# A change to a kernel

A Trainium2 kernel in raw Bass for eight cores. Each change is traced through the code before it is run; then its result is given, and at the end why.

## The inputs

From the reference program:

~~~python
D_MODEL = 1024
BATCH = 8
SEQ = 4096
DEPTH = 2
N_EVEN = (DEPTH + 1) // 2
N_ODD = DEPTH // 2
D_A = D_MODEL // 2
CONV_WIDTH = 31
CONV_PAD = CONV_WIDTH // 2
N_POOL = 4
POOL_WINDOWS = (2, 4, 8, 16)
D_B = D_MODEL // 2
G_POOL = D_B // N_POOL
N_FOURIER = 4
D_C = D_MODEL // 2
H_C = D_C // N_FOURIER
N_SGU = 4
D_D = D_MODEL // 2
H_D = D_D // N_SGU
CHUNK = 128
D_IN_EVEN = 2 * D_A + D_B
D_IN_ODD = D_C + 2 * D_D
D_MIX = D_A + D_B
D_FF = ((8 * D_MODEL // 3 + 255) // 256) * 256
EPS = 1e-6
kernel_name = "hybrid_conv_pool_fourier_sgu_encoder"
def setup_inputs(seed: int = 0) -> dict:
    key = jax.random.key(seed)
    ks = jax.random.split(key, 24)
    f32 = jnp.float32
    nrm = lambda k, shape, scale: jax.random.normal(k, shape, f32) * scale
    return {
        'x': jax.random.normal(ks[0], (BATCH, SEQ, D_MODEL), f32),
        'mix_norm_g': 1.0 + nrm(ks[1], (DEPTH, D_MODEL), 0.02),
        'ffn_norm_g': 1.0 + nrm(ks[2], (DEPTH, D_MODEL), 0.02),
        'ev_w_in': nrm(ks[3], (N_EVEN, D_MODEL, D_IN_EVEN), D_MODEL ** -0.5),
        'ev_conv_w': nrm(ks[4], (N_EVEN, CONV_WIDTH, D_A), CONV_WIDTH ** -0.5),
        'ev_conv_b': nrm(ks[5], (N_EVEN, D_A), 0.02),
        'ev_ln_g': 1.0 + nrm(ks[6], (N_EVEN, D_A), 0.02),
        'ev_ln_b': nrm(ks[7], (N_EVEN, D_A), 0.02),
        'ev_pool_w': nrm(ks[8], (N_EVEN, N_POOL, G_POOL, G_POOL), G_POOL ** -0.5),
        'ev_pool_scale': 1.0 + nrm(ks[9], (N_EVEN, N_POOL, G_POOL), 0.02),
        'ev_w_out': nrm(ks[10], (N_EVEN, D_MIX, D_MODEL), D_MIX ** -0.5),
        'od_w_in': nrm(ks[11], (N_ODD, D_MODEL, D_IN_ODD), D_MODEL ** -0.5),
        'od_fourier_w': nrm(ks[12], (N_ODD, N_FOURIER, H_C, H_C), H_C ** -0.5),
        'od_v_ln_g': 1.0 + nrm(ks[13], (N_ODD, N_SGU, H_D), 0.02),
        'od_v_ln_b': nrm(ks[14], (N_ODD, N_SGU, H_D), 0.02),
        'od_spatial_w': nrm(ks[15], (N_ODD, N_SGU, CHUNK, CHUNK), CHUNK ** -0.5),
        'od_spatial_b': 1.0 + nrm(ks[16], (N_ODD, N_SGU, CHUNK), 0.02),
        'od_w_out': nrm(ks[17], (N_ODD, D_MIX, D_MODEL), D_MIX ** -0.5),
        'ffn_w_gate': nrm(ks[18], (DEPTH, D_MODEL, D_FF), D_MODEL ** -0.5),
        'ffn_w_up': nrm(ks[19], (DEPTH, D_MODEL, D_FF), D_MODEL ** -0.5),
        'ffn_w_down': nrm(ks[20], (DEPTH, D_FF, D_MODEL), D_FF ** -0.5),
        'final_norm_g': 1.0 + nrm(ks[21], (D_MODEL,), 0.02),
    }
~~~

## The kernel

This version passes the check below. Parts that the changes do not touch are left out, as marked.

~~~python
import numpy as np
from contextlib import ExitStack
import concourse.bass as bass
import concourse.mybir as mybir
from concourse.bass_utils import run_bass_kernel_spmd
F32 = mybir.dt.float32
BF16 = mybir.dt.bfloat16
AF = mybir.ActivationFunctionType
ALU = mybir.AluOpType
S = 4096
D = 1024
DFF = 2816
NT = S // 128
NJ = DFF // 128
EPS = 1e-6
KB = 1024
NSLOT = 4
# ... lines 18 to 22 left out
    def to(self, *key):
        self.n += self.step
        self.count[key] = self.n
        return self.sem, self.step
    def at(self, *key):
        return self.sem, (self.step if self.known is None else self.known[key])
# ... lines 29 to 33 left out
    def wait_ge(self, *events):
        for sem, n in events:
            if n and self.passed.get(id(sem), 0) < n:
                self.engine.wait_ge(sem, n)
                self.passed[id(sem)] = n
# ... lines 39 to 90 left out
def program(nc, known):
# ... lines 92 to 97 left out
    wst = nc.dram_tensor("wst", [2, NJ, 128, 8, 512], BF16, kind="Internal").ap()
    parked = nc.dram_tensor("parked", [2, 128, 7, D], BF16, kind="Internal").ap()
# ... lines 100 to 111 left out
    pe, act, dve, pool, sp = [Queue(e) for e in (nc.tensor, nc.scalar, nc.vector, nc.gpsimd, nc.sync)]
# ... lines 113 to 165 left out
    wgu = [tile("wgu", 168 * KB, [NSLOT, 4, 4, 128], BF16), tile("wgu", 152 * KB, [NSLOT, 4, 4, 128], BF16)]
# ... lines 167 to 214 left out
    cast_st, sums_st, wsl_ld = landing("cast_st", 2), landing("sums_st", NSLOT), landing("wsl_ld", 3)
    park_st, park_ld = landing("park_st"), landing("park_ld")
    wo_ld, wgu_ld, wd_ld = landing("wo_ld", 4), landing("wgu_ld", NSLOT), landing("wd_ld", 4)
# ... lines 218 to 221 left out
    warmed, gain, prod, trp, utp, gv, pqm, cvm, wfm, lnt, opm, gu, dn = [signal(n) for n in (
        "warmed", "gain", "prod", "trp", "utp", "gv", "pqm", "cvm", "wfm", "lnt", "opm", "gu", "dn")]
    cm, um, vm, svm, setm, f1m, fxm, fgm = [signal(n) for n in ("cm", "um", "vm", "svm", "setm", "f1m", "fxm", "fgm")]
# ... lines 225 to 227 left out
    init, scaled, wsum, hsum, summed, hT_dve, umul, pooled, wgen, gscaled, wfv, bn, aggr, lnm, added, mul = [signal(n) for n in (
        "init", "scaled", "wsum", "hsum", "summed", "hT_dve", "umul", "pooled", "wgen", "gscaled", "wfv", "bn", "aggr", "lnm", "added", "mul")]
# ... lines 230 to 317 left out
    def op_at(c, j, lag):
        return [8 * (c + 1) + n for n in range(8) if c < 3 and
                min(NJ, max(0, (5 * n // 2 + 1 if c else 3 + 2 * n) + lag)) == j]
# ... lines 321 to 338 left out
    def tensor_engine():
# ... lines 340 to 385 left out
        def conv(i, blk):
# ... lines 387 to 396 left out
            last.then_inc(*cvm.to(i, blk))
# ... lines 398 to 412 left out
        def out_proj(l, t, part=None):
# ... lines 414 to 417 left out
            for nh in range(2):
                for kk in order if part is None else order[4 * part:4 * part + 4]:
# ... lines 420 to 422 left out
                    elif l == 0:
                        pe.wait_ge(lns.at(t // 2))
                    elif kk >= 4:
# ... lines 426 to 431 left out
        def gate_up(l, c, j, h):
            n = c * NJ + j
            t0 = c * 8 + h * 4
            for w in range(2):
                b = take(1, ("gu", l, n, h, w), (mul if w else silu).at(l, n, h))
                pe.wait_ge(wgu_ld[n % NSLOT].at(l, n), *[hT(l, t) for t in range(t0, t0 + 4)])
                for kk in range(8):
                    last = mm(ps[:, b, :], lhsT=wgu[l][:, n % NSLOT, BLOCK[w][kk // 4], kk % 4, :], rhs=BIG[:, t0:t0 + 4, kk, :],
                              start=kk == 0, stop=kk == 7)
                last.then_inc(*gu.to(l, n, h, w))
# ... lines 442 to 448 left out
        def product(l, c, j, name):
# ... lines 450 to 456 left out
            elif name == "P2":
                bank(4, ("X", l, n), summed.at(l, n, "gate 0"))
            elif name == "P7":
                bank(2 + j % 2, ("Z", l, n), summed.at(l, n, "gate 1"))
            elif name == "P6":
                pe.wait_ge(copied.at(l, n, "P1"))
            elif name == "P5":
                pe.wait_ge(copied.at(l, n, "P1 + P6"))
            elif name == "P3":
# ... lines 466 to 475 left out
        def sevenths(l, c):
            for j in range(NJ):
# ... lines 478 to 480 left out
                for t in op_at(c, j, 1):
# ... lines 482 to 486 left out
                for t in op_at(c, j, 1):
# ... lines 488 to 507 left out
        def feed_forward(l):
            for c in range(4):
# ... lines 510 to 514 left out
                for j, h in slices(c):
                    if c == 0 and h == 0 and j < 4:
                        if j < 3:
                            to_channels((l, 5 + j), hb_op(l, 5 + j), hT(l, 5 + j))
                        elif l == 0:
# ... lines 520 to 524 left out
                    if h == 1:
                        for t in op_at(c, j, 1):
# ... lines 527 to 672 left out
        def twiddles(h, groups):
            for n in groups:
# ... lines 675 to 681 left out
                last.then_inc(*fgm.to(h, n))
# ... lines 683 to 689 left out
        for i in range(NT):
# ... lines 691 to 694 left out
            elif i < 16:
# ... lines 696 to 727 left out
    def scalar_engine():
# ... lines 729 to 767 left out
        def conv_out(i, blk):
            act.wait_ge(cvm.at(i, blk))
# ... lines 770 to 793 left out
        def square_op(l, t):
            act.wait_ge(added.at(l, "op", t))
            if 4 <= t < 8:
                act.wait_ge(trp.at(l, t - 4))
            elif t >= 9 and t % 8 > 0:
                act.wait_ge(op_spill.at(l, t - 1))
            elif t >= 16 and l == 0:
                act.wait_ge(mix_st[0].at(t - 10))
            square((l, t), hb_op(l, t), row(l, "op", t))
        def square_ff(l, t):
# ... lines 804 to 806 left out
            elif t % 8 == 1 and t < 24:
                act.wait_ge(hT_dve.at(l, t + 14))
            elif l == 0:
# ... lines 810 to 820 left out
        def sevenths(l, c):
            for j in range(NJ + 1):
                n = c * NJ + j
                if j:
                    copy_out(l, c, j - 1, "P1 + P6 + P5", fourth[l, c][:], mul.at(l, n - 2, 1))
                if j < NJ:
                    copy_out(l, c, j, "P1", first[l, c][j % 2][:],
                             *([mul.at(l, n - 2, 0)] if j > 1 else [mul.at(l, n - 1 - j, 1), sums_st[3].at(l, NJ - 3)]))
                    if j == 0:
                        square_ff(l, c * 8 - 1)
                    silu_of(l, c, j, 0)
                    copy_out(l, c, j, "P1 + P6", second[l, c][j % 2][:],
                             mul.at(l, n - 2, 1) if j > 1 else
                             (park_st.at(l), prod.at(l, 2 * NJ - 1, "P4"), opm.at(l, NT - 1, None, 1))[c - 1])
                if j:
                    silu_of(l, c, j - 1, 1)
                for t in op_at(c, j, 1) if j < NJ else []:
                    square_op(l, t)
        def store_sums(l, n):
            w, s = wgu[l][:, n % NSLOT], n % NSLOT
            act.wait_ge(wsum.at(l, n, "T4"))
            nc.scalar.dma_start(out=wst[l, n][:, 4:8].rearrange("p a n -> p (a n)"),
                                in_=w.rearrange("p a k q -> p (a k q)")).then_inc(*sums_st[s].to(l, n))
        def feed_forward(l):
            for c in range(4):
                if c:
                    sevenths(l, c)
                for j, h in slices(c) if c == 0 else []:
                    n = c * NJ + j
                    if c == 0 and h == 0 and j < 3:
                        channels_out((l, 5 + j), 5 + j)
                    if h and j:
                        store_sums(l, n - 1)
                    act.wait_ge(gu.at(l, n, h, 0), *tmp_free(l, n, h))
                    activation(out=tmp[:], in_=ps[:, bank_of["gu", l, n, h, 0], :],
# ... lines 856 to 864 stand in the diff
                                    ln_norm(4 + m)
                                if j == 2 * m + 5:
                                    ln_norm(8 + m)
                if c == 0:
                    store_sums(l, NJ - 1)
                for i in range(8):
                    if l == 0 and c == 0:
                        ln_silu(LN_LATE[i])
                    if i < 7 or (l, c) == (0, 3):
                        square_ff(l, c * 8 + i)
        before = {}
        prior = None
        for l in range(2):
            for c in range(4):
                for j, h in slices(c):
                    before[l, c * NJ + j, h] = prior
                    prior = (l, c * NJ + j, h)
        def tmp_free(l, n, h):
            return [mul.at(*before[l, n, h])] if before[l, n, h] else []
        act.wait_ge(init.at("silw"))
        activation(out=silw[:, 0:2], in_=silw[:, 0:2], func=AF.Sigmoid)
        square_in(0)
        square_in(1)
        channels_out(("in", 0), 0)
        square_in(2)
        square_in(3)
        gate_half(0, 0)
        gate_half(1, 0)
        channels_out(("in", 2), 2)
        gate_half(2, 0)
        square_in(4)
        gate_half(3, 0)
# ... lines 897 to 949 left out
        for i in range(8):
            if i in (2, 4, 6):
                channels_out((0, i - 2), i - 2)
            square_op(0, i)
# ... lines 954 to 989 left out
        def twiddled(h, n):
            act.wait_ge(fgm.at(h, n))
# ... lines 992 to 1006 left out
        for i in range(NT):
# ... lines 1008 to 1011 left out
            elif i < 16:
# ... lines 1013 to 1035 left out
        for i in range(8):
            if 2 <= i < 7:
                channels_out((1, i - 2), i - 2)
            square_op(1, i)
# ... lines 1040 to 1048 left out
    def vector_engine():
        tt, stt, copy = nc.vector.tensor_tensor, nc.vector.scalar_tensor_tensor, nc.vector.tensor_copy
# ... lines 1051 to 1080 left out
        def pool_unit(f, sl, g, step):
# ... lines 1082 to 1087 left out
            if step == 0:
# ... lines 1089 to 1104 left out
                elif sl == 1:
# ... lines 1106 to 1119 left out
            elif step <= g:
# ... lines 1121 to 1125 left out
            else:
# ... lines 1127 to 1130 left out
                if at_edge:
# ... lines 1132 to 1135 left out
                    tt(out=sub[:, 0:n], in0=sub[:, 0:n], in1=BIG[:, top + e0:top + e1, 4 * hi + g, qe],
                       op=ALU.subtract).then_inc(*pooled.to(f, sl, g, "edge"))
                    dve.wait_ge(pooled.now())
                stt(out=BIG[:, top + half:top + 16, 4 + g, q0:q0 + 64], in0=a[:, 0:16 - half, 1:65], scalar=1.0 / w,
                    in1=X(half, 16, q0, q0 + 64), op0=ALU.mult,
                    op1=ALU.subtract).then_inc(*pooled.to(f, sl, g, "mean"))
                stt(out=BIG[:, top:top + half, 4 + g, q0:q0 + 64], in0=a[:, 16 - half:16, 0:64], scalar=1.0 / w,
                    in1=X(0, half, q0, q0 + 64), op0=ALU.mult,
                    op1=ALU.subtract).then_inc(*pooled.to(f, sl, g, "mean 0"))
# ... lines 1145 to 1156 left out
        def weights(i):
            if i == 0:
                dve.wait_ge(wsh_ld.at(), conv_ld.at(), hT_in(28), hT_in(29))
            elif i == 2:
                dve.wait_ge(pqm.at(7, 3))
            elif i >= 4:
                dve.wait_ge(cvm.at(i - 4, 1))
# ... lines 1164 to 1166 left out
        def ln_stat(n, part=None):
            t0, t1 = LN_GROUPS[n]
            r = n % 2
            ta, tb = (t0, t1) if part is None else (t0 + 2 * part, t0 + 2 * part + 2)
            dve.wait_ge(cvo.at(15, t0 // 16))
            if n in LN_BEFORE:
                dve.wait_ge(lroot.at(LN_BEFORE[n]), lnm.at(LN_BEFORE[n]))
            for t in range(ta, tb):
                dve.wait_ge(aggr.now())
                nc.vector.bn_stats(out=bst[:, t - t0, :], in_=z[t // 16][:, t % 16, :]).then_inc(*bn.to(t))
            dve.wait_ge(bn.now())
            for t in range(ta, tb):
                nc.vector.bn_aggr(out=mv[:, r, t - t0, :], in_=bst[:, t - t0, :]).then_inc(*aggr.to(n, t))
        def ln_shift(n):
            t0, t1 = LN_GROUPS[n]
            r, m = n % 2, t1 - t0
            dve.wait_ge(lroot.at(n))
            stt(out=rs[:, r, 1, 0:m], in0=mv[:, r, 0:m, 0], scalar=-1.0, in1=rs[:, r, 0, 0:m], op0=ALU.mult,
                op1=ALU.mult).then_inc(*lnm.to(n))
        def fold_out(g):
            dve.wait_ge(wfm.at(g, 1))
            copy(out=wo[0][:, 4 + g, 512:1024], in_=ps[:, bank_of["wf", g] + 1, :]).then_inc(*wfv.to(g))
        def gain_scaled(i, t, o):
            dve.wait_ge(gbc_ld.at(i))
            ts(out=o, in0=t[:], scalar1=RD, scalar2=None, op0=ALU.mult).then_inc(*gscaled.to(i))
        def add_op(l, t):
            b = bank_of["op", l, t]
            x = row(l, "op", t)
            dve.wait_ge(row_ld(l, "op", t), opm.at(l, t, 1 if l == 0 and t < 2 else None, 1))
            tt(out=x, in0=x, in1=flat(b), op=ALU.add).then_inc(*added.to(l, "op", t))
        def scale_op(l, t):
            g = gbc1[:] if l == 0 and t < 8 else flat(6)
            scale((l, t), hb_op(l, t), row(l, "op", t), g, gscaled.at("up" if l == 0 and t >= 8 else 1 + 2 * l))
        def add_ff(l, t):
            b = bank_of["dn", l, t]
            x = row(l, "ff", t)
            dve.wait_ge(row_ld(l, "ff", t), dn.at(l, t, 1))
            tt(out=x, in0=x, in1=flat(b), op=ALU.add).then_inc(*added.to(l, "ff", t))
        def scale_ff(l, t):
            if l == 0:
# ... lines 1207 to 1222 stand in the diff
            dve.wait_ge(*[hT(l, t) for t in range(8 * c, 8 * c + 8)])
            dve.wait_ge(gu.at(l, NJ - 1, 1, 1) if c == 1 else prod.at(l, c * NJ - 1, "P4"))
            tt(out=s[0], in0=part(1, 0), in1=part(1, 1), op=ALU.add).then_inc(*hsum.to(l, c, 0))
            tt(out=s[2], in0=part(0, 0), in1=part(1, 0), op=ALU.subtract).then_inc(*hsum.to(l, c, 2))
            dve.wait_ge(hsum.at(l, c, 0))
            tt(out=s[1], in0=s[0], in1=part(0, 0), op=ALU.subtract).then_inc(*hsum.to(l, c, 1))
            dve.wait_ge(hsum.at(l, c, 1))
            tt(out=s[3], in0=part(0, 1), in1=s[1], op=ALU.subtract).then_inc(*hsum.to(l, c, 3))
        def add_half(l, t, nh):
            x = row(l, "op", t)[:, nh * 512:(nh + 1) * 512]
            dve.wait_ge(row_ld(l, "op", t), opm.at(l, t, None, nh))
            tt(out=x, in0=x, in1=ps[:, bank_of["op", l, t, nh], :], op=ALU.add).then_inc(*added.to(l, "op", t, nh))
            added.count[l, "op", t] = added.n
        def gate_or_up(l, c, j, name, o, ready, b):
            n = c * NJ + j
            dve.wait_ge(copied.at(l, n, ready), prod.at(l, n, b))
            tt(out=o, in0=o, in1=ps[:, bank_of["X" if b == "P2" else "Z", l, n], :],
               op=ALU.add).then_inc(*summed.to(l, n, name))
        def sevenths(l, c):
            for j in range(NJ + 1):
                n = c * NJ + j
                if j:
                    gate_or_up(l, c, j - 1, "up 1", fourth[l, c][:], "P1 + P6 + P5", "P7")
                if j < NJ:
                    gate_or_up(l, c, j, "gate 0", first[l, c][j % 2][:], "P1", "P2")
                    if j == 0:
                        scale_ff(l, c * 8 - 1)
                    for t in op_at(c, j, 1):
                        add_half(l, t, 0)
                if j:
                    dve.wait_ge(silu.at(l, n - 1, 0), prod.at(l, n - 1, "P3"))
                    tt(out=gT[:, j - 1, 0:512], in0=first[l, c][(j - 1) % 2][:], in1=ps[:, bank_of["Y", l, n - 1], :],
                       op=ALU.mult).then_inc(*mul.to(l, n - 1, 0))
                    gate_or_up(l, c, j - 1, "gate 1", second[l, c][(j - 1) % 2][:], "P1 + P6", "P4")
                for t in op_at(c, j, 1) if j < NJ else []:
# ... lines 1258 to 1262 left out
                if j < NJ:
                    for t in op_at(c, j, 5):
                        turn_op(l, t)
                    for t in op_at(c, j, 2):
                        scale_op(l, t)
                if l == 0 and c == 3 and 2 <= j < 18:
                    turn_h(j - 2)
        def feed_forward(l):
            units = list(UNITS)
            def pool_next(n):
                for _ in range(n):
                    if units:
                        pool_unit(1, *units.pop(0))
            for c in range(4):
                if c:
                    sevenths(l, c)
                for j, h in slices(c) if c == 0 else []:
                    n = c * NJ + j
                    if c == 0 and h == 0 and j == 0:
                        scale_op(l, 7)
                    if c == 0 and h == 0 and j == 3 and l == 0:
                        dve.wait_ge(gscaled.at(1), *gain_after[0])
                        copy(out=flat(6), in_=gbc1[:]).then_inc(*gscaled.to("up"))
                    if c == 0 and l == 0 and j < 16:
                        dve.wait_ge(lno.at(j))
                    if c == 0 and l == 1 and 4 <= j < 12:
                        dve.wait_ge(row_st(1, "op", (7, 1, 2, 3)[(j - 4) // 2]))
                    dve.wait_ge(silu.at(l, n, h), gu.at(l, n, h, 1))
                    tt(out=gT[:, j, h * 512:(h + 1) * 512], in0=tmp[:], in1=ps[:, bank_of["gu", l, n, h, 1], :],
                       op=ALU.mult).then_inc(*mul.to(l, n, h))
                    if h == 0:
                        if l == 0 and c == 0 and j >= 11:
                            pool_next(1)
# ... lines 1296 to 1324 stand in the diff
                    turn_op(l, t)
                if c < 3:
                    activation_sums(l, c + 1)
                for i in range(8):
                    t = c * 8 + i
                    if l == 1 and t == NT - 1:
                        break
                    add_ff(l, t)
                    if i < 7 or c == 3:
                        scale_ff(l, t)
        memset(silw[:], 0.0).then_inc(*init.to("silw"))
        memset(warm[:], 0.0).then_inc(*init.to("warm"))
        memset(ones32[:], RD).then_inc(*init.to("ones32"))
        memset(onesr[:], 1.0).then_inc(*init.to("onesr"))
        scale_in(0)
        scale_in(1)
        channels_out(("in", 1), 1)
        scale_in(2)
        scale_in(3)
        channels_out(("in", 3), 3)
        value_half(0, 0)
        value_half(1, 0)
        scale_in(4)
        value_half(2, 0)
        value_half(3, 0)
        scale_in(5)
        value_half(4, 0)
        channels_out(("in", 5), 5)
        for t in range(4):
            value_half(t, 1)
        scale_in(6)
        value_half(4, 1)
# ... lines 1357 to 1394 left out
        ln_stat(0)
        ln_shift(0)
        ln_stat(1)
        ln_shift(1)
        ln_stat(2)
        ln_shift(2)
        ln_stat(3)
        for i in range(8):
            add_op(0, i)
            if i in (3, 5):
                channels_out((0, i - 2), i - 2)
            if i:
                scale_op(0, i - 1)
            if i == 0:
                ln_shift(3)
# ... lines 1410 to 1423 left out
        def v_norm(t):
            tg, ti = divmod(t, 4)
            dve.wait_ge(vroot.at(t))
            for h in range(4):
                v = vt[:, t % 8, h * 128:(h + 1) * 128]
                last = ts(out=v, in0=v, scalar1=mvo[:, tg % 2, ti, h, 0:1], scalar2=rso[:, tg % 2, ti, h:h + 1],
                          op0=ALU.subtract, op1=ALU.mult)
# ... lines 1431 to 1451 left out
        def twiddled(h, n):
            dve.wait_ge(fgm.at(h, n))
# ... lines 1454 to 1493 left out
        for i in range(8):
            add_op(1, i)
            if i:
                scale_op(1, i - 1)
# ... lines 1498 to 1505 left out
        for nh in range(2):
            o = x[:, nh * 512:(nh + 1) * 512]
            stt(out=o, in0=o, scalar=ssb[:, 0, :], in1=gfin[:, nh * 512:(nh + 1) * 512], op0=ALU.mult,
                op1=ALU.mult).then_inc(*scaled.to("last", nh))
    def gpsimd_engine():
        tt, dma = nc.gpsimd.tensor_tensor, nc.gpsimd.dma_start
        def inverse_root(key):
            s = ssb[:, key[1] % 8, :]
            pool.wait_ge(squares.at(*key), consts.at("epsd"))
            tt(out=s, in0=s, in1=epsd[:], op=ALU.add).then_inc(*sumeps.to(*key))
            pool.wait_ge(sumeps.at(*key))
            tt(out=s, in0=s, in1=cst2[:, 0, 0:1], op=ALU.pow).then_inc(*root.to(*key))
        def load_w(w, h):
            c0 = 256 * h
            dma(out=w_ev[:, w, :, c0:c0 + 256],
                in_=T["ev_w_in"][w].rearrange("k p n -> p k n")[:, :, c0:c0 + 256]).then_inc(*w_ld[2 * w + h].to("ev"))
        def load_x(t):
            dma(out=x_row(t), in_=T["x"][t]).then_inc(*x_sem(t).to(t))
        def load_w_out(l):
            for i in (4, 6, 0, 2):
                o, i_ = halves(wo[l][:, i:i + 2, :].rearrange("p k n -> p (k n)"),
                               T[("ev_w_out", "od_w_out")[l]][i:i + 2].rearrange("k b p n -> (k b) p n"))
                dma(out=o, in_=i_).then_inc(*wo_ld[i // 2].to(l))
        def ln_root(n):
            t0, t1 = LN_GROUPS[n]
            o, m = rs[:, n % 2, 0, 0:t1 - t0], t1 - t0
            pool.wait_ge(aggr.at(n, t1 - 1))
            if n in LN_BEFORE:
                pool.wait_ge(lno.at(LN_GROUPS[LN_BEFORE[n]][1] - 1))
            tt(out=o, in0=mv[:, n % 2, 0:m, 1], in1=cst2[:, 1, 0:m], op=ALU.add).then_inc(*lsum.to(n))
            pool.wait_ge(lsum.at(n))
            tt(out=o, in0=o, in1=cst2[:, 0, 0:m], op=ALU.pow).then_inc(*lroot.to(n))
# ... lines 1538 to 1557 stand in the diff
                pool.wait_ge(*[sums_st[m % NSLOT].at(l, m) for m in range(NJ - NSLOT, NJ)])
            else:
                pool.wait_ge(prod.at(l, n - 3, "P4"))
            if s == 2:
                pool.wait_ge((park_st.at(l), prod.at(l, 2 * NJ - 1, "P4"), opm.at(l, NT - 1, None, 1))[c - 1])
            dma(out=wsl[l, c][s][:].rearrange("p a k q -> p (a k q)"),
                in_=wst[l, n % NJ][:, 1:8].rearrange("p a n -> p (a n)")).then_inc(*wsl_ld[s].to(l, n))
        def fetch_down(l, j):
            if l == 0 and j >= 6:
                pool.wait_ge(lno.at(16 + j - 6))
            elif l == 0:
                pool.wait_ge(pooled.at("done", 1))
            elif 10 <= j < 18:
                pool.wait_ge(vnp.at(NT - 1))
            else:
                pool.wait_ge(fgm.at(3, 7))
            o, i = halves(wd[:, j, :], T["ffn_wd"][l, j])
            dma(out=o, in_=i).then_inc(*wd_ld[wd_group(l, j)].to(l))
        def feed_forward(l):
            for c in range(4):
# ... lines 1578 to 1595 stand in the diff
                if l == 0 and c == 3:
                    pool.wait_ge(prod.at(0, 4 * NJ - 1, "P4"), mul.at(0, 4 * NJ - 1, 1), opm.at(0, NT - 1, None, 1),
                                 hT_dve.at("mix", 15))
                    for i in range(3):
                        dma(out=w_od[:, i, :, :],
                            in_=T["od_w_in"][i].rearrange("k p n -> p k n")).then_inc(*w_ld[2 * i].to("od"))
                for t in range(c * 8, c * 8 + 8):
                    if l == 0 or t < NT - 1:
                        inverse_root(("mix" if l == 0 else "fin", t))
                    if l == 0 and c:
                        cast(1, t - 8)
                    if c == 0 and t == 6:
                        fetch_sums(l, NJ + 1)
        nc.gpsimd.memset(cst2[:, 0, :], -0.5).then_inc(*consts.to("power"))
        nc.gpsimd.memset(cst2[:, 1, :], float(EPS)).then_inc(*consts.to("eps"))
        nc.gpsimd.memset(epsd[:], float(D * EPS)).then_inc(*consts.to("epsd"))
        dma(out=ident[:], in_=T["ident"]).then_inc(*ident_ld.to())
        for t in range(1, 4):
            load_x(t)
        load_w(WG, 0)
        inverse_root(("in", 0))
        load_w(WA, 0)
        inverse_root(("in", 1))
        load_x(4)
        inverse_root(("in", 2))
        load_w(WG, 1)
        inverse_root(("in", 3))
        load_x(5)
        load_w(WA, 1)
        load_x(6)
        load_x(7)
        load_w(WP, 0)
        load_w(WP, 1)
        for t in range(4, 12):
            inverse_root(("in", t))
        for t in range(7, NT):
            if t + 5 < NT:
                inverse_root(("in", t + 5))
            cast(0, t - 8)
            if t == 9:
                o, i = halves(wsh[:].rearrange("p a b -> p (a b)"), T["ev_conv"])
                dma(out=o, in_=i).then_inc(*wsh_ld.to())
            if t == 12:
                dma(out=maskf[:], in_=T["mask"]).then_inc(*conv_ld.to())
                dma(out=brow[0:1, :], in_=T["ev_conv_b"]).then_inc(*conv_ld.to())
                dma(out=pwT[:], in_=T["ev_pool_wT"]).then_inc(*conv_ld.to())
                pool.wait_ge(gain.at())
                for v in (0, 272):
                    nc.gpsimd.memset(UT[:, :, :, v:v + 16], 0.0).then_inc(*pads.to())
        pool.wait_ge(pooled.at("done", 0), umul.at(NT - 1))
        load_w_out(0)
        for n in range(4):
# ... lines 1648 to 1656 stand in the diff
            dma(out=o, in_=T[n]).then_inc(*four_ld.to())
        for o, n in ((swT[:], "od_spatial_wT"), (sel8[0:8, :], "sel8"), (sb8[0:8, :], "od_spatial_b"),
                     (blT[0:8, :], "od_vln_b")):
            dma(out=o, in_=T[n]).then_inc(*gate_ld.to())
        def v_root(t):
            tg, ti = divmod(t, 4)
            o = rso[:, tg % 2, ti]
            pool.wait_ge(vag.at(t))
            tt(out=o, in0=mvo[:, tg % 2, ti, :, 1], in1=cst2[:, 1, 0:4], op=ALU.add).then_inc(*vsum.to(t))
            pool.wait_ge(vsum.at(t))
            tt(out=o, in0=o, in1=cst2[:, 0, 0:4], op=ALU.pow).then_inc(*vroot.to(t))
        def v_gain(t):
            pool.wait_ge(vno.at(t), vln_ld.at())
            if t >= 6:
                pool.wait_ge(svm.at(t - 6))
            tt(out=vn[:, t % 6, :], in0=vt[:, t % 8, :], in1=vln[:], op=ALU.mult).then_inc(*vnp.to(t))
        pool.wait_ge(mix_st[0].at(NT - 2), mix_st[1].at(NT - 1))
        for i in range(NT):
            if i in (16, 18):
                o, i_ = halves(gcs[:, (i - 16) // 2].rearrange("p a b -> p (a b)"), T["gcs"][(i - 16) // 2])
                dma(out=o, in_=i_).then_inc(*gcs_ld.to())
            if i >= 1:
                v_root(i - 1)
            if i >= 3:
                v_gain(i - 3)
        v_root(NT - 1)
        for t in range(NT - 3, NT):
            v_gain(t)
        pool.wait_ge(um.at(7, 3), vm.at(NT - 1))
        load_w_out(1)
        for j in range(10, 18):
# ... lines 1688 to 1696 stand in the diff
        tt(out=s0, in0=s0, in1=epsd[:], op=ALU.add).then_inc(*sumeps.to("last", 0))
        pool.wait_ge(squares.at("last", 1), sumeps.at("last", 0))
        tt(out=s1, in0=s1, in1=s0, op=ALU.add).then_inc(*sumeps.to("last", 1))
        pool.wait_ge(sumeps.at("last", 1))
        tt(out=s1, in0=s1, in1=cst2[:, 0, 0:1], op=ALU.pow).then_inc(*root.to("last"))
    def sync_engine():
        dma = nc.sync.dma_start
        def load_x(t):
            if t >= 10:
                sp.wait_ge(w_ld[2 * WP].at("ev"), w_ld[2 * WP + 1].at("ev"))
            elif t >= 8:
                sp.wait_ge(w_ld[2 * WA + 1].at("ev"))
            if t >= 8:
                sp.wait_ge(scaled.at("in", t - 8 if t < 12 else t - 4))
            dma(out=x_row(t), in_=T["x"][t]).then_inc(*x_sem(t).to(t))
        def load_edge(f):
            if f:
                sp.wait_ge(gscaled.at("up"))
            dma(out=ptmp[f][1][:], in_=T["pedge"]).then_inc(*pedge_ld.to(f))
        def load_gain(i, t):
            dma(out=t[:], in_=T["norm_g"][i]).then_inc(*gbc_ld.to(i))
        def load_row(l, kind, t):
            slot, prior = row_slot[l, kind, t], row_before[l, kind, t]
            if prior:
                sp.wait_ge(row_st(l, *prior))
                if prior[0] == "op":
                    sp.wait_ge(scaled.at(l, prior[1]))
                elif l == 0:
                    sp.wait_ge(scaled.at("mix", prior[1]))
            if kind == "ff":
                sp.wait_ge(row_st(l, "op", t))
            elif l == 1:
                for i in range(15, -1, -1):
                    sp.wait_ge(row_st(0, "ff", t // 16 * 16 + i))
            src = (xres, xr1)[l] if kind == "ff" else (T["x"], xnat)[l]
            dma(out=row(l, kind, t), in_=src[t]).then_inc(*rows[slot].to("ld", l, kind, t))
        def store_op(l, t):
            sp.wait_ge(added.at(l, "op", t))
            dma(out=(xres, xr1)[l][t], in_=row(l, "op", t)).then_inc(*rows[row_slot[l, "op", t]].to("st", l, "op", t))
        def store_ff(l, t):
            r = rows[row_slot[l, "ff", t]]
            if l == 0:
                sp.wait_ge(added.at(0, "ff", t))
                dma(out=xnat_ph[t // 16, t % 16], in_=row(0, "ff", t)).then_inc(*r.to("st", 0, "ff", t))
            else:
                sp.wait_ge(scaled.at("fin", t))
                dma(out=out[t], in_=row(1, "ff", t)).then_inc(*r.to("st", 1, "ff", t))
        def store_h(t):
            sp.wait_ge(scaled.at("mix", t))
            dma(out=hdr_ph[t // 16, t % 16], in_=hbr[:, t % 2]).then_inc(*mix_st[t % 2].to(t))
        def quarter_h(t):
            for i in range(15, -1, -1):
                u = t // 16 * 16 + i
                sp.wait_ge(mix_st[u % 2].at(u))
            sp.wait_ge(mul.at(0, 3 * NJ - 1, 1), opm.at(0, NT - 1, None, 1), prod.at(0, 3 * NJ - 1, "P4"))
            if t >= 8:
                sp.wait_ge(h_quarters[t % 8].at(t - 8))
            if t >= 16:
                sp.wait_ge(dn.at(0, NT - 1, 1))
            for q in range(4):
                dma(out=quartered(h_stage(t)[32 * q:32 * q + 32]),
                    in_=quarter(hdr[t], q)).then_inc(*h_quarters[t % 8].to(t))
        def quarter_op(l, t):
            sp.wait_ge(op_spill.at(l, t))
            if t % 8:
                sp.wait_ge(hT_dve.at(l, t - 1))
            elif t > 8 and l == 0:
                sp.wait_ge(mix_st[1].at(t - 9))
            for q in range(4):
                dma(out=quartered(hbr[32 * q:32 * q + 32, 1]),
                    in_=quarter(hop[l, t], q)).then_inc(*op_quarters.to(l, t))
# ... lines 1768 to 1773 stand in the diff
            else:
                sp.wait_ge(svo.at(NT - 1), f_act.at("g", 3, 7), f_dve.at("g", 3, 6))
            dma(out=parked[l, :, i], in_=BIG[:, 24 + i].rearrange("p k q -> p (k q)")).then_inc(*park_st.to(l))
        def unpark(l, i):
            sp.wait_ge(park_st.at(l), prod.at(l, 2 * NJ - 1, "P4"), mul.at(l, 2 * NJ - 1, 1))
            dma(out=BIG[:, 24 + i].rearrange("p k q -> p (k q)"), in_=parked[l, :, i]).then_inc(*park_ld.to(l))
        def feed_forward(l):
# ... lines 1781 to 1786 stand in the diff
                        spill_op(l, t)
                    for t in op_at(c, j, -2):
                        load_row(l, "op", t)
                    for t in op_at(c, j, 1):
                        store_op(l, t)
                    for t in op_at(c, j, 3):
                        quarter_op(l, t)
                    if l == 0 and c == 0 and j == 4:
                        load_edge(1)
                    if l == 0 and c == 0 and j == 10:
                        load_gain(2, gbc2)
                    if l == 0 and c == 3 and 1 <= j < 17:
                        quarter_h(j - 1)
                load_row(l, "ff", c * 8)
                for i in range(11):
                    t = c * 8 + i
                    if i >= 3 and l == 0:
                        store_h(t - 3)
                    if 2 <= i < 10 and (l == 0 or t - 2 < NT - 1):
                        store_ff(l, t - 2)
                    if 1 <= i < 8:
                        load_row(l, "ff", t)
                    if l == 0 and c == 0 and 1 <= i < 8:
                        park(0, i - 1)
                    if c == 1 and 1 <= i < 8:
                        unpark(l, i - 1)
        load_x(0)
        dma(out=grow[0:1, :], in_=T["norm_g"][0][0:1, :]).then_inc(*grow_ld.to())
        for t in range(8, 14):
            load_x(t)
        for t in range(7, NT):
            if t + 7 < NT:
                load_x(t + 7)
            if t == 16:
                load_edge(0)
        sp.wait_ge(pqm.at(7, 3))
        load_gain(1, gbc1)
        for t in range(5):
# ... lines 1825 to 1830 stand in the diff
        feed_forward(0)
        for t in range(16, NT):
            quarter_h(t)
        sp.wait_ge(*[c_st[i].at(28 + i) for i in range(4)])
        dma(out=ctm[:].rearrange("p g c -> p (g c)"),
            in_=cdr.rearrange("(p g) c -> p (g c)", g=32)).then_inc(*ctm_ld.to())
        sp.wait_ge(scaled.at("mix", NT - 1))
        load_gain(3, gbc3)
        sp.wait_ge(f1m.at(3, 7))
        for t in range(4):
            load_row(1, "op", t)
        sp.wait_ge(svo.at(NT - 1))
# ... lines 1843 to 1848 stand in the diff
        sp.wait_ge(gscaled.at(3))
        load_gain(4, gfin)
        feed_forward(1)
        sp.wait_ge(scaled.at("last", 0))
        dma(out=out[NT - 1][:, 0:512], in_=row(1, "ff", NT - 1)[:, 0:512]).then_inc(*last_st[0].to())
        sp.wait_ge(last_st[0].at(), *[row_st(1, "ff", t) for t in (NT - 4, NT - 3, NT - 2)])
    with es:
        tensor_engine()
        scalar_engine()
        vector_engine()
        gpsimd_engine()
        sync_engine()
    return {n: s.count for n, s in signals.items()}
def build():
    counts = program(bass.Bass("TRN2", target_bir_lowering=False), None)
    nc = bass.Bass("TRN2", target_bir_lowering=False)
    program(nc, counts)
    return nc
def _rep(v, n=128):
    return np.ascontiguousarray(np.broadcast_to(np.asarray(v, np.float32).reshape(1, -1), (n, v.size)))
def blocks(a):
    return np.ascontiguousarray(a.reshape((128, -1) + a.shape[1:]).swapaxes(0, 1)).reshape(a.shape)
def prep_inputs(inputs):
    f = lambda a: np.ascontiguousarray(np.asarray(a, dtype=np.float32))
    g = {}
    mg, fg, fin = f(inputs["mix_norm_g"]), f(inputs["ffn_norm_g"]), f(inputs["final_norm_g"])
    g["norm_g"] = np.stack([_rep(mg[0]), _rep(fg[0]), _rep(mg[1]), _rep(fg[1]), _rep(fin)], axis=0)
    def win(w, order):
        v = blocks(f(w)[0]).reshape(8, 128, 3, 512)[:, :, order]
        return np.ascontiguousarray(v.transpose(2, 0, 1, 3))
    g["ev_w_in"] = win(inputs["ev_w_in"], [2, 0, 1])
    g["od_w_in"] = win(inputs["od_w_in"], [0, 1, 2])
# ... lines 1881 to 1886 left out
    gu = np.stack([wg, wu], axis=0).transpose(1, 4, 3, 0, 2, 5).reshape(2, NJ, 128, 4, 512)
    g["ffn_wgu"] = np.ascontiguousarray(gu[:, :, :, [2, 0, 1, 3]].transpose(0, 1, 3, 2, 4))
# ... lines 1889 to 1925 left out
~~~

## The check

Each version is built for the chip and then run in the instruction-level simulator with its race detector on. The run must end, and the outputs must be finite and agree with the reference within bounds. A version can fail by a data race, a semaphore race, a deadlock, NaN or inf, wrong values, a read of memory that it has not written, or a refusal by the build. The simulator fills memory that was never written with NaN and refuses most reads of bytes that still belong to an earlier tile.

## Change 1, to the kernel above

~~~diff
--- before.py
+++ after.py
@@ -856,9 +856,10 @@
                                func=AF.Silu).then_inc(*silu.to(l, n, h))
                     if l == 0 and c == 0 and h == 0 and j in (4, 6, 8, 10):
                         ln_silu(2 + j // 2)
+                    if h == 0:
+                        for t in op_at(c, j, 2):
+                            square_op(l, t)
                     if h == 1:
-                        for t in op_at(c, j, 1):
-                            square_op(l, t)
                         if l == 0 and c == 0:
                             for m in range(4):
                                 if j == 2 * m + 2:
@@ -1207,16 +1208,6 @@
                 scale(("mix", t), hbr[:, t % 2], row(0, "ff", t), gbc2[:], gscaled.at(2))
             else:
                 scale(("fin", t), row(1, "ff", t), row(1, "ff", t), gfin[:], gscaled.at(4))
-        def weight_sums(l, n):
-            w = wgu[l][:, n % NSLOT]
-            u0, g0, g1, u1 = [w[:, i] for i in range(4)]
-            dve.wait_ge(gu.at(l, n, 1, 1))
-            tt(out=g0, in0=u0, in1=g0, op=ALU.subtract).then_inc(*wsum.to(l, n, "T1"))
-            tt(out=u0, in0=u1, in1=u0, op=ALU.subtract).then_inc(*wsum.to(l, n, "T3"))
-            dve.wait_ge(wsum.at(l, n, "T3"))
-            tt(out=u1, in0=u1, in1=g0, op=ALU.subtract).then_inc(*wsum.to(l, n, "T2"))
-            dve.wait_ge(wsum.at(l, n, "T2"))
-            tt(out=g1, in0=g1, in1=u1, op=ALU.subtract).then_inc(*wsum.to(l, n, "T4"))
         def activation_sums(l, c):
             part = lambda h, k: BIG[:, 8 * c + 4 * h:8 * c + 4 * h + 4, 4 * k:4 * k + 4, :].rearrange("p t k q -> p k t q")
             s = [hs[c][:, i].rearrange("p k (t q) -> p k t q", t=4) for i in range(4)]
@@ -1296,29 +1287,29 @@
                         if l == 0 and c == 0 and j in (4, 6, 8, 10):
                             ln_stat(6 + j // 2, 0)
                         continue
-                    weight_sums(l, n)
+                    for m in range(4) if l == 0 else []:
+                        if j == 2 * m + 2:
+                            ln_shift(4 + m)
+                        if j == 2 * m + 5:
+                            ln_shift(8 + m)
+                    for m in range(4) if l == 0 else []:
+                        if j == 2 * m + 1:
+                            ln_stat(4 + m)
+                        if j == 2 * m + 4:
+                            ln_stat(8 + m, 1)
+                    for t in op_at(c, j, 2):
+                        scale_op(l, t)
                     for t in op_at(c, j, 5):
                         turn_op(l, t)
-                    for t in op_at(c, j, 2):
-                        scale_op(l, t)
-                    for t in op_at(c, j, 1):
-                        add_op(l, t)
-                    if c == 0 and l == 0:
+                    if l == 0:
                         if j == 4:
                             for g in range(4):
                                 copy(out=hx2[:, g, :], in_=BIG[:, 24:32, 4 + g, 63]).then_inc(*pooled.to(1, "halo", g))
                             pool_start(1)
                         if j in (5, 7, 9, 10) or j >= 11:
                             pool_next(1 if j < 11 else 2)
-                        for m in range(4):
-                            if j == 2 * m + 2:
-                                ln_shift(4 + m)
-                            if j == 2 * m + 5:
-                                ln_shift(8 + m)
-                            if j == 2 * m + 1:
-                                ln_stat(4 + m)
-                            if j == 2 * m + 4:
-                                ln_stat(8 + m, 1)
+                    for t in op_at(c, j, 1):
+                        add_op(l, t)
                     if c == 0 and j == 14:
                         gain_scaled(2 if l == 0 else 4, gbc2 if l == 0 else gfin, (gbc2 if l == 0 else gfin)[:])
                 for t in op_at(c, NJ, 5):
@@ -1538,20 +1529,16 @@
         def cast(l, j):
             if 0 <= j < NJ:
                 dma(out=wst[l, j][:, 0:4], in_=T["ffn_wgu"][l, j].rearrange("a p n -> p a n")).then_inc(*cast_st[l].to())
-        def fetch(l, n):
-            if n >= NJ:
-                return
-            s = n % NSLOT
-            if n >= NSLOT:
-                pool.wait_ge(sums_st[s].at(l, n - NSLOT))
-            elif l == 0:
-                pool.wait_ge(cvm.at(2 * s + 1, 1))
-            else:
-                pool.wait_ge(fgm.at(3, 7))
-            if n < NSLOT:
-                pool.wait_ge(cast_st[l].at())
-            dma(out=wgu[l][:, s].rearrange("p a k q -> p (a k q)"),
-                in_=wst[l, n][:, 0:4].rearrange("p a n -> p (a n)")).then_inc(*wgu_ld[s].to(l, n))
+        def weight_sums(l, n):
+            w = wgu[l][:, n % NSLOT]
+            u0, g0, g1, u1 = [w[:, i] for i in range(4)]
+            pool.wait_ge(gu.at(l, n, 1, 1))
+            tt(out=g0, in0=u0, in1=g0, op=ALU.subtract).then_inc(*wsum.to(l, n, "T1"))
+            tt(out=u0, in0=u1, in1=u0, op=ALU.subtract).then_inc(*wsum.to(l, n, "T3"))
+            pool.wait_ge(wsum.at(l, n, "T3"))
+            tt(out=u1, in0=u1, in1=g0, op=ALU.subtract).then_inc(*wsum.to(l, n, "T2"))
+            pool.wait_ge(wsum.at(l, n, "T2"))
+            tt(out=g1, in0=g1, in1=u1, op=ALU.subtract).then_inc(*wsum.to(l, n, "T4"))
         def fetch_sums(l, n):
             c, s = n // NJ, n % 3
             if n < NJ + 3:
@@ -1578,18 +1565,20 @@
                 for j in range(NJ):
                     if c and j < NJ - 3:
                         fetch_sums(l, c * NJ + j + 3)
-                    for t in op_at(c, j, 1):
+                    for t in op_at(c, j, 1 if c else 2):
                         inverse_root((l, t))
                     for n in wd_at(l, j) if c == 0 else []:
                         fetch_down(l, n)
-                    if c == 0 and j:
-                        fetch(l, j + NSLOT - 1)
                     if l == 0 and c == 0:
                         for m in range(4):
                             if j == 2 * m + 1:
                                 ln_root(4 + m)
                             if j == 2 * m + 4:
                                 ln_root(8 + m)
+                    if c == 0 and j:
+                        weight_sums(l, j - 1)
+                if c == 0:
+                    weight_sums(l, NJ - 1)
                 for n in range(NJ * (c + 1), NJ * (c + 1) + 3) if c < 3 else []:
                     if c or n % 3 < 2:
                         fetch_sums(l, n)
@@ -1648,9 +1637,6 @@
             ln_root(n)
         for i in range(8):
             inverse_root((0, i))
-            if i in (0, 3):
-                fetch(0, 2 * (i // 3))
-                fetch(0, 2 * (i // 3) + 1)
         feed_forward(0)
         pool.wait_ge(dn.at(0, NT - 1, 1))
         for o, n in ((cs128[:], "cs128"), (fw[:], "od_fourier_w"), (f32m[:], "f32m")):
@@ -1688,9 +1674,6 @@
             fetch_down(1, j)
         for i in range(8):
             inverse_root((1, i))
-            if i in (0, 3):
-                fetch(1, 2 * (i // 3))
-                fetch(1, 2 * (i // 3) + 1)
         feed_forward(1)
         s0, s1 = ssb[:, 7, :], ssb[:, 0, :]
         pool.wait_ge(squares.at("last", 0))
@@ -1768,6 +1751,20 @@
         def spill_op(l, t):
             sp.wait_ge(scaled.at(l, t))
             dma(out=hop[l, t], in_=hb_op(l, t)).then_inc(*op_spill.to(l, t))
+        def fetch(l, n):
+            if n >= NJ:
+                return
+            s = n % NSLOT
+            if n >= NSLOT:
+                sp.wait_ge(sums_st[s].at(l, n - NSLOT))
+            elif l == 0:
+                sp.wait_ge(cvm.at(2 * s + 1, 1))
+            else:
+                sp.wait_ge(fgm.at(3, 7))
+            if n < NSLOT:
+                sp.wait_ge(cast_st[l].at())
+            dma(out=wgu[l][:, s].rearrange("p a k q -> p (a k q)"),
+                in_=wst[l, n][:, 0:4].rearrange("p a n -> p (a n)")).then_inc(*wgu_ld[s].to(l, n))
         def park(l, i):
             if l == 0:
                 sp.wait_ge(lns.at(LN_LATE[i // 2]), pooled.at("done", 1))
@@ -1781,6 +1778,8 @@
             for c in range(4):
                 for j in range(NJ):
                     if c == 0:
+                        if j:
+                            fetch(l, j + NSLOT - 1)
                         if l == 1 and j < 7:
                             park(1, j)
                     for t in op_at(c, j, 2):
@@ -1825,6 +1824,9 @@
             sp.wait_ge(cvm.at((9, 11, 11, 15, 15)[t], 1))
             load_row(0, "op", t)
         for i in range(8):
+            if i in (0, 3):
+                fetch(0, 2 * (i // 3))
+                fetch(0, 2 * (i // 3) + 1)
             store_op(0, i)
             if 1 <= i < 4:
                 load_row(0, "op", i + 4)
@@ -1843,6 +1845,9 @@
         for t in range(4, 7):
             load_row(1, "op", t)
         for i in range(8):
+            if i in (0, 3):
+                fetch(1, 2 * (i // 3))
+                fetch(1, 2 * (i // 3) + 1)
             store_op(1, i)
             if i == 1:
                 load_row(1, "op", 7)
~~~

### Trace

1. Hunks in order.
 - ACT feed_forward: `square_op` moves from `h == 1`, lag 1, to `h == 0`, lag 2 (`squares`, the `hb_op` rows).
 - DVE: `weight_sums` is removed (the `wgu` slots, `wsum`).
 - DVE loop: the call `weight_sums(l, n)` is gone, `ln_shift` and `ln_stat` move ahead of the scale, turn and pooling work, and `add_op` goes last.
 - Pool: `fetch` is removed and `weight_sums` is added with `pool.wait_ge` (`wgu`, `wsum`, `gu`).
 - Pool feed_forward: `inverse_root` takes lag 2 when `c == 0`, the fetch call is gone, `weight_sums(l, j - 1)` comes after `ln_root`, and `weight_sums(l, NJ - 1)` comes after the loop.
 - Pool prologues: two pairs of initial fetches are removed.
 - SP: `fetch` is added with the same waits on `sp`, called for `j >= 1` in feed_forward and in both prologues (`wgu_ld`, `wst`).

2. Legality of the moved sums. `tt` in `gpsimd_engine` is `nc.gpsimd.tensor_tensor`. Its operands are slices of `wgu[l]`, BF16 tiles placed by `tile("wgu", ...)`. No operand is a `ps` bank, so the Trainium skill's rule that GpSimd cannot reach PSUM is not touched. T2 reads `g0` from T1 and `u1`. The wait is on T3, which T1 precedes in the `wsum` count, so reaching T3's count takes T1's increment too. T4 reads `g1` and `u1` after the wait on T2. The read-after-write dependences among the sums have semaphore waits.

3. The moved fetch. `fetch(l, n)` on SP still waits for `sums_st[s].at(l, n - NSLOT)`, and for the first four slots on `cvm` or `fgm` plus `cast_st`. The transfer is BF16 to BF16, from `wst` to `wgu`, with no cast, so a DMA from SP is permitted. At j = 1 it calls `fetch(l, 4)` into slot 0 after `sums_st[0].at(l, 0)`, at j = 2 `fetch(l, 5)` into slot 1, and at j = 18 `fetch(l, 21)`, the last. From j = 19 on, `n >= NJ` returns. The slot reuse is closed by the `sums_st` wait; what feeds that wait is the next matter.

4. Lags of `op_at` for c = 0: `3 + 2 * n + lag`. Lag 1 gives j = 4, 6, ..., 18; lag 2 gives 5, 7, ..., 19. DVE runs `add_op` for t = 8 at (4, 1) and ACT squares it at (5, 0), waiting on `added`. Pool's `inverse_root` for t = 8 comes at its j = 5, and DVE's `scale_op` at (5, 1). Does DVE block an earlier step that ACT needs? `add_op` at (4, 1) follows mul(4, 1) and needs nothing from (5, 0). For the last, t = 15: add at (18, 1), square at (19, 0), root at j = 19, scale at (19, 1). The chain is consistent on its own.

5. Does Pool's `inverse_root` delay `weight_sums` in a way that bites ACT? At Pool's j = 5 it waits for the square of t = 8, issued by ACT at (5, 0). ACT needs `wsum.at(l, 4, "T4")` only at (5, 1), through `store_sums(l, n - 1)`. If (5, 0) precedes (5, 1) this link alone makes no cycle. The definition of `slices` is left out, so its exact interleaving is not established.

6. `ln_root` is the other thing Pool does ahead of `weight_sums` in the same iteration. For l = 0, c = 0, at j = 1 (m = 0) the printed order is:
 - `if j == 2 * m + 1: ln_root(4 + m)`, that is `ln_root(4)`,
 - then `weight_sums(l, j - 1)`, that is `weight_sums(0, 0)`.
 `ln_root(4)` begins with `pool.wait_ge(aggr.at(n, t1 - 1))`, group 4's last statistic.

7. Who produces that statistic? DVE's `ln_stat(4 + m)` under `if j == 2 * m + 1`, after the `h == 0` branch's `continue`, so at slice (1, 1). Calls elsewhere: the prologue prints `ln_stat(0)` to `ln_stat(3)`, and the `h == 0` call `ln_stat(6 + j // 2, 0)` for j in (4, 6, 8, 10) covers groups 8 to 11. Group 4 therefore comes from (1, 1). In that slice DVE first executes `dve.wait_ge(silu.at(l, n, h), gu.at(l, n, h, 1))` with n = 1, h = 1, and the multiply. So `aggr` for group 4 lies behind Silu of (1, 1).

8. Who produces Silu of (1, 1)? ACT, in the loop body for j = 1, h = 1. Before the activation stands `if h and j: store_sums(l, n - 1)`, here `store_sums(0, 0)`. Its first instruction is `act.wait_ge(wsum.at(l, n, "T4"))`. This wait is in ACT's own stream, so the Silu behind it cannot issue until T4 of n = 0 is done.

9. Before the change T4 of n = 0 came from DVE, at slice (0, 1), which needed only `gu.at(0, 0, 1, 1)` and mul(0, 1). Now it comes from Pool, behind `ln_root(4)`. The circle:
 - ACT at (1, 1) waits for `wsum` T4 of n = 0.
 - Pool would produce it after `ln_root(4)`, which waits for `aggr` of group 4.
 - DVE would produce that after mul(1, 1), which waits for `silu` of (1, 1).
 - ACT would produce that after its wait on `wsum`.

10. Is there a way out? Could the `passed` shortcut skip ACT's wait? T4 of (0, 0) is the fourth increment of `wsum`, and no earlier `wsum` is issued, so nothing has passed it. Could `aggr` reach its count from other groups? Counts are assigned in DVE program order, and the increments behind (1, 1) are later ones. Could the order of slices change it? The circle uses only the body of one slice, (1, 1), on ACT and DVE, so any interleaving of the slices leaves it. Pool's wait holds its whole stream, since `weight_sums` is issued behind it by the same sequencer.

11. Remaining places, briefly. SP stops as well: `fetch(0, 4)` at j = 1 waits for `sums_st[0].at(0, 0)`, the store ACT cannot issue. The same pattern would return at j = 3, 5, 7 for groups 5 to 7, and at j = 4 and later for the `ln_root(8 + m)` calls, whose `ln_stat(8 + m, 1)` is at (j, 1). Layer 1 has no `ln_root`, so it would not meet this circle. The reorder of DVE's `ln_stat` ahead of the pooling does not help, because it still follows the multiply in (1, 1).

12. Weighing. The operands, the slot reuse and the shifted lags hold on the printed lines. The circle between ACT, Pool and DVE at (1, 1) of layer 0 is met on every schedule, early in the first feed-forward and before any output is stored. The forecast is a deadlock.

Verdict before the run: it deadlocks (chance of passing: 3 in 100).

### Result

The version deadlocked.

~~~text
DeadlockException: Deadlock detected!
simulate(): machine quiescent with 5 timeline(s) still parked — deadlock:
  Core 0: ACT waits for PL, PL waits for DVE, DVE waits for ACT.
  Core 0: ACT is stuck at I-15084 (EventSemaphore, just before kernel.py:842): wsum (Sem217) is 0 and must be >= 4. PL I-22425 (TensorTensor, kernel.py:1536) would add 1, but comes 6 instructions after I-22419, where PL is stuck; 175 more instructions would add to it.
  Core 0: PL is stuck at I-22419 (EventSemaphore, just before kernel.py:1526): aggr (Sem227) is 8 and must be >= 10. DVE I-18331 (BNStatsAggregate, kernel.py:1180) would add 1, but comes 8 instructions after I-18323, where DVE is stuck; 23 more instructions would add to it.
  Core 0: DVE is stuck at I-18323 (EventSemaphore, just before kernel.py:1282): silu (Sem209) is 5 and must be >= 6. ACT I-15088 (Activation, kernel.py:855) would add 1, but comes 4 instructions after I-15084, where ACT is stuck; 346 more instructions would add to it.
  Core 0: PE is stuck at I-2510 (EventSemaphore, just before kernel.py:439): silu (Sem209) is 5 and must be >= 6. ACT I-15088 (Activation, kernel.py:855) would add 1, but comes 4 instructions after I-15084, where ACT is stuck; 346 more instructions would add to it.
  Core 0: SP is stuck at I-23930 (EventSemaphore, just before kernel.py:1766): sums_st0 (Sem131) is 0 and must be >= 16. ACT I-15085 (DMACopy, kernel.py:842) would add 16, but comes 1 instruction after I-15084, where ACT is stuck; 11 more instructions would add to it.
~~~

## Trying a fix

Steps 6 to 9 of the trace found this circle: `wsum` 0 of 4, `aggr` 8 of 10 and `silu` 5 of 6 are its three waits. Pool must issue `weight_sums(l, j - 1)` before this iteration's `ln_root`, `inverse_root` and `fetch_down`, whose waits can lie behind ACT's `store_sums`.

~~~diff
--- before.py
+++ after.py
@@ -1566,4 +1566,6 @@
                     if c and j < NJ - 3:
                         fetch_sums(l, c * NJ + j + 3)
+                    if c == 0 and j:
+                        weight_sums(l, j - 1)
                     for t in op_at(c, j, 1 if c else 2):
                         inverse_root((l, t))
@@ -1576,6 +1578,4 @@
                             if j == 2 * m + 4:
                                 ln_root(8 + m)
-                    if c == 0 and j:
-                        weight_sums(l, j - 1)
                 if c == 0:
                     weight_sums(l, NJ - 1)
~~~

At the top of iteration j the sums need only `gu` of slice (j - 1, 1), so ACT can pass `store_sums` at (j, 1), and the statistics and roots follow. Two risks remain in left-out lines: `wd_at` may place a `fetch_down` whose `pooled` wait lies a slice ahead, and `pool_start(1)`, now before `add_op`, may wait for `load_edge(1)`, which SP issues after `store_op`. A pass is more likely than not. Chance of passing: 70 in 100.

The patched version passed the check.

The pass confirms that the circle is gone and that neither risk in the forecast, both guesses at left-out lines, stopped the run. The patch cures the fault, was not run on a chip, and keeps the whole change. "must issue" overstates it: only `ln_root` is shown to need the later place. Putting the sums before `inverse_root` and `fetch_down` too was not tested alone, and those two now queue behind `gu`.

## Why change 1 failed

A wait in an in-order queue holds everything behind it, so moved work inherits every wait ahead of it. In the passing kernel DVE made the sums of n = 0 at slice (0, 1), before anything of slice (1, 1).

A chip would hang too (not run): the order is in the instruction streams, and the Trainium skill's "Debugging Trainium Hangs" lists an unsatisfiable set of semaphore waits as a cause.

The trace in hindsight. Steps 6 to 9 decided it, and SP's wait on `sums_st0`, predicted in step 11, appears too.

Two slips in step 1. "`add_op` goes last": at `j == 14` `gain_scaled` still follows it. "two pairs of initial fetches are removed": each of the two prologues loses two pairs, so four pairs, eight fetches. Step 6 is also wrong to call `ln_root` "the other thing Pool does ahead of `weight_sums`": the `fetch_down` calls for `wd_at(l, j)` stand there too, with waits on `lno` or `pooled` in layer 0. `wd_at` is left out, but Pool was held at `aggr`, so no such call held it first.

Steps 4 and 5 rested on the left-out `slices`. If (0, 0), (0, 1) and (1, 0) precede (1, 1), the `silu` count shows that two more slices do as well. The pass of the patched version shows no deadlock from the new lags. The repeats in step 11 at later j follow from the code but were not reached.

To carry over. When work another engine waits for is moved to a new queue, list every wait already ahead of it in that queue, in its own iteration and in earlier ones, and follow each to see whether its producer sits behind the very wait the moved work must satisfy.
